# A change to a kernel

A Trainium2 kernel in raw Bass. Each change is traced through the code before it is run; then its result is given, and at the end why.

## The inputs

From the reference program:

~~~python
D_MODEL = 1024
BATCH = 1
SEQ = 512
DEPTH = 2
DEC_BATCH = 8
DEC_SEQ = 4
PAST_LEN = 2048
PAGE_SIZE = 128
HEAD_DIM = 64
EPS = 1e-6
ROPE_THETA = 10000.0
NEG_INF = -1e30
BIG = 1e9
FOX_HEADS = 8
FOX_WIDTH = FOX_HEADS * HEAD_DIM
FOX_QBLOCK = 128
FOX_GATE_BIAS = 4.0
POOL_WINDOWS = (2, 4, 8, 16)
POOL_GROUPS = len(POOL_WINDOWS)
POOL_WIDTH = D_MODEL - FOX_WIDTH
POOL_GROUP_CH = POOL_WIDTH // POOL_GROUPS
POOL_BUF = max(POOL_WINDOWS) - 1
AB_IN = 3 * FOX_WIDTH + FOX_HEADS + POOL_WIDTH
NSA_HEADS = D_MODEL // HEAD_DIM
NSA_KV_HEADS = 4
NSA_KV_WIDTH = NSA_KV_HEADS * HEAD_DIM
NSA_BRANCHES = 3
NSA_IN = NSA_HEADS * HEAD_DIM + 6 * NSA_KV_WIDTH + NSA_BRANCHES * NSA_HEADS
CMP_BLOCK = 32
CMP_STRIDE = 16
CMP_HIDDEN = 256
SEL_BLOCK = 64
SEL_TOPK = 16
WINDOW = 512
NSA_QBLOCK = 32
D_FF = ((8 * D_MODEL + 3 * 256 - 1) // (3 * 256)) * 256
N_AB = (DEPTH + 1) // 2
N_NSA = DEPTH // 2
kernel_name = 'fox_pool_nsa_adaln_decoder_step'
~~~

The reference program's inputs, by name, type and shape:

~~~text
x_prompt: float32 [1, 512, 1024]
x_sample: float32 [8, 4, 1024]
cache_fox_k: float32 [1, 160, 128, 8, 64]
cache_fox_v: float32 [1, 160, 128, 8, 64]
cache_fox_logf: float32 [1, 160, 128, 8]
state_pool: float32 [1, 8, 15, 512]
cache_nsa_kc: float32 [1, 160, 128, 4, 64]
cache_nsa_vc: float32 [1, 160, 128, 4, 64]
cache_nsa_ks: float32 [1, 160, 128, 4, 64]
cache_nsa_vs: float32 [1, 160, 128, 4, 64]
state_nsa_kw: float32 [1, 8, 512, 4, 64]
state_nsa_vw: float32 [1, 8, 512, 4, 64]
page_table: int32 [8, 16]
c_prompt: float32 [1, 1024]
c_sample: float32 [8, 1024]
w_mod: float32 [2, 1024, 6144]
b_mod: float32 [2, 6144]
norm_mix: float32 [2, 1024]
norm_ffn: float32 [2, 1024]
w_up: float32 [2, 1024, 5632]
w_down: float32 [2, 2816, 1024]
ab_w_in: float32 [1, 1024, 2056]
ab_b_fgate: float32 [1, 8]
ab_q_norm: float32 [1, 64]
ab_k_norm: float32 [1, 64]
ab_pool_map: float32 [1, 4, 128, 128]
ab_pool_scale: float32 [1, 512]
ab_w_out: float32 [1, 1024, 1024]
nsa_w_in: float32 [1, 1024, 2608]
nsa_b_gate: float32 [1, 48]
nsa_q_norm: float32 [1, 64]
nsa_k_norm: float32 [1, 3, 64]
nsa_cmp_pos_k: float32 [1, 32, 64]
nsa_cmp_w1_k: float32 [1, 2048, 256]
nsa_cmp_w2_k: float32 [1, 256, 64]
nsa_cmp_pos_v: float32 [1, 32, 64]
nsa_cmp_w1_v: float32 [1, 2048, 256]
nsa_cmp_w2_v: float32 [1, 256, 64]
nsa_w_out: float32 [1, 1024, 1024]
~~~

## The kernel

This version passes the check below. Parts that the changes do not touch are left out, as marked.

~~~python
from contextlib import ExitStack, contextmanager
import numpy as np
import concourse.bass as bass
from concourse import mybir
F32 = mybir.dt.float32
I32 = mybir.dt.int32
U32 = mybir.dt.uint32
F32R = mybir.dt.float32r
ALU = mybir.AluOpType
ACT = mybir.ActivationFunctionType
AX = mybir.AxisListType
ds = bass.ds
P = 128
D = 1024
KD = D // P
TP = 512
NB = 8
TS = 4
NS = NB * TS
NT = TP + NS
HALF = NT // 2
PT_TILES = TP // P
PAST = 2048
PAGE = 128
HD = 64
# ... lines 26 to 29 left out
FH = 8
DFF = 2816
KF = DFF // P
NSA_BR = 3
# ... lines 34 to 37 left out
NCMP_P = TP // STRIDE - 1
# ... lines 39 to 46 left out
FIRST = 94000
CONST = 6 * P + 2 * NT + 4 * RUN + PT_TILES * NCMP_P + 1 + NSEL + NS + 1
def meal_tile(tile):
    return tile[:, 0:512], tile[:, 512:].rearrange("p (s n) -> p s n", n=2048)
def take(engine, semaphore, value=1):
    engine.wait_ge(semaphore, value)
    engine.sem_clear(semaphore)
class Chain:
    def __init__(self, engine, semaphore):
        self.engine, self.semaphore = engine, semaphore
    def __call__(self, instruction):
        instruction.then_inc(self.semaphore, 1)
        self.engine.wait_ge(self.semaphore, 1)
        self.engine.sem_clear(self.semaphore)
class Kernel:
    def __init__(self, nc, ins, outs):
        self.nc, self.i, self.o = nc, ins, outs
        self.top = ExitStack()
        self.stages = 0
        self.ended = []
    @contextmanager
    def stage(self):
        nc = self.nc
        self.flush()
        self.stages += 1
        number = self.stages
        semaphores, made = ExitStack(), []
        with ExitStack() as held:
            def sb(name, shape, dt=F32):
                return held.enter_context(nc.sbuf_tensor(f"{name}_{number}", shape, dt))
            def sem(name):
                made.append(semaphores.enter_context(nc.semaphore(f"{name}_{number}")))
                return made[-1]
            yield sb, sem
        self.ended.append((semaphores, made))
    def flush(self):
        made = [s for _, m in self.ended for s in m]
# ... lines 84 to 97 left out
    def keep(self, name, shape, dt=F32):
        return self.top.enter_context(self.nc.sbuf_tensor(name, shape, dt))
    def setup(self, early_sem):
        nc, i = self.nc, self.i
        self.ps = self.top.enter_context(nc.psum_tensor("ps", [P, 8, 512], F32))
        ps = self.ps
# ... lines 104 to 108 left out
        self.ident, self.bd, self.rot, self.after, self.dmask = (part(P) for _ in range(5))
# ... lines 110 to 120 left out
        self.X = self.keep("X", [P, KD, NT])
        self.H = self.keep("H", [P, KD, NT])
# ... lines 123 to 127 left out
        self.root = self.beyond("Rfirst", [P, NT], EARLY - 4 * NT)[:, :]
# ... lines 129 to 131 left out
        X, VT, CT, CN = self.X, self.VT, self.CT, self.CN
        with self.stage() as (sb, sem):
# ... lines 134 to 137 left out
            silu, tr, xev, dc, vectors = sem("silu"), sem("tr"), sem("xev"), sem("dc"), sem("vectors")
            sums = {x: sem("x_" + x) for x in ("sq", "added")}
            root = dict(V=sb("V", [P, NT])[:, :], S=sb("S", [P, NT])[:, :], R=self.root, sem={x: sem("n_" + x) for x in ("ms", "v", "ln", "r")})
# ... lines 141 to 227 left out
    def beyond(self, name, shape, pad):
        with ExitStack() as held:
            if pad:
                held.enter_context(self.nc.sbuf_tensor(name + "_pad", [P, pad // 4], F32))
            return held.enter_context(self.nc.sbuf_tensor(name, shape, F32))
    def mod_work(self, name, sem, MR, W, rounds, banks):
        d = dict(rounds=rounds, banks=banks, slots=W.shape[1], W=W, MR=MR)
        d["full"] = [sem(f"{name}_full{n}") for n in range(d["slots"])]
        return d | {x: sem(f"{name}_{x}") for x in ("used", "rows", "turned", "added")}
# ... lines 237 to 266 left out
    def norm_tiles(self, sb, sem, l, which, spare, root=None):
        mod = self.mod
        if root is None:
            S, V, R = spare + [sb(x, [P, NT])[:, :] for x in ("S", "V", "R")[len(spare):]]
        else:
            S, V, R = None, None, root
        n = dict(V=V, R=R, S=S, A=sb("A", [P, KD, 9]), sem={x: sem("n_" + x) for x in self.NORM_SEMS})
        n["sh"] = mod[:, l, 24 * which:24 * which + 8, :]
        n["sc"] = mod[:, l, 24 * which + 8:24 * which + 16, :]
        n["gain"] = self.VT[:, 96 + 16 * which + 8 * l:96 + 16 * which + 8 * l + 8]
        return n
    SQUARES, SUM = 6, 7
    def square(self, act, n, k):
        if k >= 2:
            act.wait_ge(n["added"], k - 1)
        self.nc.scalar.activation(self.H[:, self.SQUARES if k else self.SUM, :], self.X[:, k, :], ACT.Square).then_inc(n["sq"], 1)
    def add_square(self, dve, link, n, k):
        dve.wait_ge(n["sq"], k + 1)
        link(self.nc.vector.tensor_tensor(self.H[:, self.SUM, :], self.H[:, self.SUM, :], self.H[:, self.SQUARES, :], ALU.add))
        dve.sem_inc(n["added"], 1)
    def root_act(self, act, n):
        nc, s = self.nc, n["sem"]
# ... lines 289 to 292 left out
    def root_pe(self, pe, n):
        for half in range(2):
            last = self.nc.tensor.matmul(self.ps[:, half, 0:HALF], self.ones, self.H[:, self.SUM, half * HALF:(half + 1) * HALF], start=True, stop=True)
        last.then_inc(n["sem"]["ms"], 1)
    def root_dve(self, dve, link, n, meanwhile):
        s, V = n["sem"], n["V"]
        dve.wait_ge(s["ms"], 1)
        link(self.nc.vector.tensor_scalar(V.rearrange("p (h n) -> p h n", h=2), self.ps[:, 0:2, 0:HALF], 1.0 / D, EPS, ALU.mult, ALU.add))
        dve.sem_inc(s["v"], 1)
# ... lines 302 to 308 stand in the diff
        act.wait_ge(s["decode"], 1)
        nc.scalar.copy(XH[:, :, TP:NT], H[:, :, TP:NT]).then_inc(s["x_high"], 1)
        for k in range(KD):
            act.wait_ge(s["h"], k + 1)
# ... lines 313 to 318 stand in the diff
    def norm_pe(self, pe, n, meal=None):
        for q in range(meal[1], meal[2]) if meal else ():
            self.mod_bite(pe, meal[0], q)
        if n["V"] is not None:
            self.root_pe(pe, n)
# ... lines 324 to 328 left out
    def norm_dve(self, dve, link, n, XH, XL, cut_first, meal=None):
        nc, ps, X, H, s = self.nc, self.ps, self.X, self.H, n["sem"]
# ... lines 331 to 343 left out
        def low(k):
            dve.wait_ge(s["x_high"], k + 2)
            nc.vector.scalar_tensor_tensor(XL[:, k, 0:TP], H[:, k, 0:TP], sh[:, k, 0:1], XH[:, k, 0:TP].bitcast(F32),
                                           ALU.add, ALU.subtract).then_inc(s["x_cut"], 1)
        for k in range(KD):
            nc.vector.scalar_tensor_tensor(H[:, k, 0:TP], X[:, k, 0:TP], A[:, k, 0:1], R[:, 0:TP], ALU.mult, ALU.mult).then_inc(s["h"], 1)
            if k == 0:
                dve.wait_ge(s["x_high"], 1)
                nc.vector.tensor_tensor(XL[:, :, TP:NT], H[:, :, TP:NT], XH[:, :, TP:NT].bitcast(F32), ALU.subtract).then_inc(s["x_cut"], 1)
# ... lines 353 to 357 left out
    def split(self, link, hi, lo, values):
        link(self.nc.vector.tensor_copy(hi, values))
        return self.nc.vector.tensor_tensor(lo, values, hi.bitcast(F32), ALU.subtract)
    def product(self, banks, w_hi, w_lo, x_hi, x_lo, first, last):
        for w, x, start, stop in ((w_hi, x_hi, first, False), (w_hi, x_lo, False, False), (w_lo, x_hi, False, last)):
# ... lines 363 to 369 stand in the diff
        raw_slots = 2 if K == KD else 1
# ... lines 371 to 377 stand in the diff
            free = [sem(f"w_free{s}") for s in range(raw_slots)]
            cut = [sem(f"w_cut{s}") for s in range(2)]
            used = [sem(f"w_used{s}") for s in range(2)]
            done = [sem(f"mm_done{m}") for m in range(2)]
            pfree = [sem(f"ps_free{m}") for m in range(2)]
            dc, x_high, x_cut, slices = sem("dc"), sem("x_high"), sem("x_cut"), sem("w_slices")
            GROUPS = [range(a, min(a + 4, KL)) for a in range(0, KL, 4)]
            if beside:
                beside.tiles(sb, sem, n_)
            sums = {x: sem("x_" + x) for x in ("new", "sq", "added")} if squares else None
            with nc.Block() as block:
                @block.sync
                def _(sp):
                    def load(j, part):
                        s = part % raw_slots
                        sp.dma_start(RAW[:, s, :, :], w[part * KL * P:(part + 1) * KL * P, ds(j * 256, 256)]
                                     .rearrange("(k p) n -> p k n", p=P)).then_inc(full[s], 16)
                    for s in range(raw_slots):
                        sp.sem_inc(free[s], 1)
# ... lines 397 to 419 left out
                            pe.wait_ge(n_["sem"]["x_cut"], k + 2)
# ... lines 421 to 463 left out
                def _(act):
# ... lines 465 to 468 left out
                    for k in range(0 if norm or made else K):
                        nc.scalar.copy(XH[:, k, :], x[:, k, :]).then_inc(x_high, 1)
                    for j in range(blocks):
                        for m in range(2 if residual is None else 0):
                            take(act, done[m])
                            if m == 1:
                                act.sem_inc(used[1], 1)
                            nc.scalar.copy(out[:, 2 * j + m, :].rearrange("p (h n) -> p h n", h=2),
                                           ps[:, 2 * m:2 * m + 2, 0:HALF]).then_inc(pfree[m], 1)
                        for m in range(2 if squares else 0):
                            act.wait_ge(sums["new"], 2 * j + m + 1)
                            self.square(act, sums, 2 * j + m)
                        if beside:
                            beside.scalar(act, j)
# ... lines 483 to 488 stand in the diff
                            dve.wait_ge(first[1], 16)
                        else:
                            take(dve, full[0], 16)
                        for ks in GROUPS:
# ... lines 493 to 498 stand in the diff
                        s = part % raw_slots
                        take(dve, full[s], 16)
                        take(dve, used[part])
                        link(self.split(link, WH[:, part, :, :], WL[:, part, :, :], RAW[:, s, :, :]))
                        dve.sem_inc(cut[part], 1)
                        dve.sem_inc(free[s], 1)
                    def add_block(c):
                        X, l, g = self.X, *residual
                        for m in range(2):
                            take(dve, done[m])
                            if m == 1:
                                dve.sem_inc(used[1], 1)
                            chunk = 2 * c + m
                            if squares and chunk >= 2:
                                self.add_square(dve, link, sums, chunk - 1)
                            gate = self.mod[:, l, ds(chunk + g, 1), 0:1].rearrange("p a b -> p (a b)")
                            gate_s = self.mod[:, l, ds(chunk + g, 1), 1:9].rearrange("p a b -> p (a b)")
                            for a, b, bank in ((0, HALF, 0), (HALF, TP, 1)):
                                xc = X[:, ds(chunk, 1), a:b].rearrange("p a n -> p (a n)")
                                nc.vector.scalar_tensor_tensor(xc, ps[:, 2 * m + bank, 0:b - a], gate, xc, ALU.mult, ALU.add)
                            link(nc.vector.tensor_tensor(tmp[:, :].rearrange("p (b t) -> p b t", b=NB),
                                                         ps[:, 2 * m + 1, TP - HALF:HALF].rearrange("p (b t) -> p b t", b=NB),
                                                         gate_s.unsqueeze(2).to_broadcast([P, NB, TS]), ALU.mult))
                            xs = X[:, ds(chunk, 1), TP:NT].rearrange("p a n -> p (a n)")
                            link(nc.vector.tensor_tensor(xs, xs, tmp[:, :], ALU.add))
                            dve.sem_inc(pfree[m], 1)
                            if squares:
# ... lines 526 to 531 stand in the diff
                            add_block(c)
                        if beside:
                            beside.vector(dve, link, c)
                    dve.sem_inc(used[1], 1)
                    if norm:
# ... lines 537 to 663 stand in the diff
            Y = sb("Y", [P, 5, D])
            tr, ev, st = sem("tr"), sem("ev"), sem("y_stored")
            with nc.Block() as block:
                @block.tensor
                def _(pe):
# ... lines 669 to 678 left out
                def _(dve):
                    for t in range(5):
                        w = P if t < 4 else NS
                        for half in range(2):
                            dve.wait_ge(tr, 2 * t + half + 1)
                            nc.vector.tensor_copy(Y[0:w, t, half * 512:(half + 1) * 512], ps[0:w, (2 * t + half) % 8, :]).then_inc(ev, 1)
# ... lines 685 to 688 left out
                        sp.dma_start(self.o["y_prompt"][0, t * P:(t + 1) * P, :], Y[:, t, :]).then_inc(st, 16)
                    sp.wait_ge(ev, 10)
                    sp.dma_start(self.o["y_sample"].rearrange("b t d -> (b t) d"), Y[0:NS, 4, :]).then_inc(st, 16)
                    sp.wait_ge(st, 80)
def newton(nc, link, r, v, t):
# ... lines 694 to 699 stand in the diff
        self.sums = PT[:, 9, :]
        self.XF, self.L, self.A, self.M = (PT[0:FH, n, :] for n in (10, 11, 12, 13))
        self.G = PT[:, 14:16, :].rearrange("p c n -> p (c n)")[:, 0:NB * PAGE].rearrange("p (b t) -> p b t", b=NB)
    def tiles(self, sb, sem, norm):
        self.norm = norm["sem"]
# ... lines 705 to 709 left out
    def load(self, sp):
        sp.dma_start(self.WF[:, :, :], self.k.i["ab_w_in"][:, 2048:2056].rearrange("(k p) n -> p k n", p=P)).then_inc(self.w_in, 16)
        sp.dma_start(self.FB[:, :], self.k.i["ab_b_fgate"].rearrange("o (h x) -> (o h) x", x=1)).then_inc(self.w_in, 16)
# ... lines 713 to 723 left out
        nc, ps, k_ = self.k.nc, self.k.ps, self.k
# ... lines 725 to 747 left out
        nc, ps = self.k.nc, self.k.ps
# ... lines 749 to 757 left out
    def vector(self, dve, link, j):
        nc, ps, k = self.k.nc, self.k.ps, self.k
        XF, A, L, M, NC, EP, G, TOT, LT = self.XF, self.A, self.L, self.M, self.NC, self.EP, self.G, self.TOT, self.LT
# ... lines 761 to 798 left out
class Gates:
    M = NSA_BR * 16
    def __init__(self, kernel, GT, GB):
        self.k, self.GT, self.GB = kernel, GT, GB
    def tiles(self, sb, sem, norm):
        self.norm = norm["sem"]
        self.WG, self.BG, self.G, self.DG = sb("WG", [P, KD, self.M]), sb("BG", [self.M, 1]), sb("G", [self.M, NT]), sb("DGt", [self.M, self.M, NS])
        self.w_in, self.nb, self.pre, self.ex, self.g, self.tr, self.mm = (sem("bg_" + n) for n in ("w_in", "nb", "pre", "ex", "g", "tr", "mm"))
    def load(self, sp):
        sp.dma_start(self.WG[:, :, :], self.k.i["nsa_w_in"][:, 2560:2560 + self.M].rearrange("(k p) n -> p k n", p=P)).then_inc(self.w_in, 16)
        sp.dma_start(self.BG[:, :], self.k.i["nsa_b_gate"].rearrange("o (h x) -> (o h) x", x=1)).then_inc(self.w_in, 16)
# ... lines 810 to 813 left out
    def tensor(self, pe, j):
        nc, ps, M = self.k.nc, self.k.ps, self.M
# ... lines 816 to 823 left out
        if j == 4:
# ... lines 825 to 829 left out
            flat = self.DG[:, :, :].rearrange("p c n -> p (c n)")
# ... lines 831 to 839 left out
    def vector(self, dve, link, j):
        nc, ps, M, G = self.k.nc, self.k.ps, self.M, self.G
# ... lines 842 to 851 left out
        if j == 5:
            dve.wait_ge(self.tr, 1)
            link(nc.vector.tensor_copy(self.GT[:, :, :], ps[:, 7, 0:PT_TILES * M].rearrange("p (t c) -> p t c", c=M)))
            first = self.GT[:, 0, :].rearrange("p (h r) -> p h r", r=NSA_BR)[:, :, 0]
# ... lines 856 to 858 left out
class Mixers(Kernel):
    def head_norm(self, PT, tiles, rope, loads=None, meal=None):
        nc, ps, CT = self.nc, self.ps, self.CT
# ... lines 862 to 866 left out
        with self.stage() as (sb, sem):
            SQ = sb("SQ", [P, RING, NT])
            V, R, T = sb("V", [P, NT]), sb("R", [P, NT]), sb("T", [P, NT])
            SUM, SPREAD, SAME = sb("SUM", [P, J, 32]), sb("SPREAD", [P, J, P]), sb("SAMEh", [P, 32])
            if rope:
                ROT, TA, TB = sb("ROT", [P, len(gains), P]), sb("TA", [P, 3, NT]), sb("TB", [P, 2, NT])
            made, sq, summed, v, ln, r, root, turned, b_done, rows, spread, scaled, added, dc = (sem("hn_" + n) for n in (
# ... lines 874 to 876 left out
            def halves(x):
                return x.rearrange("p (h n) -> p h n", h=2)
            with nc.Block() as block:
# ... lines 880 to 896 left out
                def _(pe):
                    def sums(j):
# ... lines 899 to 989 left out
    def to_tokens(self, PT, first, n, TOK, ring):
        nc, ps = self.nc, self.ps
        with self.stage() as (sb, sem):
# ... lines 993 to 998 left out
            def copy(engine, start):
                for u in range(start, len(units), 2):
                    t, q = units[u]
                    w = P if t < 4 else NS
                    engine.wait_ge(tr, u + 1)
                    dst, src = TOK[0:w, t, q * 512:(q + 1) * 512], ps[0:w, u % ring, :]
                    if start == 0:
                        nc.scalar.copy(dst, src).then_inc(ev[0], 1)
                    else:
                        nc.vector.tensor_copy(dst, src).then_inc(ev[1], 1)
# ... lines 1009 to 1024 left out
    def store_tokens(self, sp, TOK, stores, st):
        o, count = self.o, 0
        for name, c, width, row in stores:
            sp.dma_start(o[name + "_p"][0, 0].rearrange("(t p) h d -> p t (h d)", p=P), TOK[:, 0:4, c:c + width]).then_inc(st, 16)
            rows = o[name + "_s"][0].rearrange("b t h d -> b t (h d)")
# ... lines 1030 to 1037 left out
        nc, ps, i, o, H = self.nc, self.ps, self.i, self.o, self.H
# ... lines 1039 to 1135 left out
class PastAttention:
    R, PAGES, QUARTERS, SLOTS, BY_SP, FIRST = FH * TS, PAST // PAGE, 4, 7, 2, 5
    S, TURN, OUT, STATS = 4, 5, 6, 7
    SPREAD, SUM, NEW = 128, 129, 192
    def __init__(self, kernel, sb, sem, PT, TOK, NC, EP, first, stored, valued):
        R = self.R
        self.rows_free = ((stored, 64), (valued, 1))
        self.rows = TOK[:, 0:PT_TILES, :].rearrange("p t c -> p (t c)").rearrange("p (s a f) -> p s a f", s=2, a=self.QUARTERS)
        self.k, self.PT, self.NC, self.EP, self.first = kernel, PT, NC, EP, first
# ... lines 1145 to 1152 left out
        self.LEAST, self.ROW, self.W = sb("LEAST", [1, R]), sb("ROW", [1, P]), sb("W", [P, 3])
# ... lines 1154 to 1156 left out
        self.sp_full, self.pool_full = ([sem(f"fd_{n}_full{s}") for s in range(self.SLOTS)] for n in ("sp", "pool"))
        self.used, self.queries, self.scores, self.maxima, self.probs = (sem("fd_" + n) for n in ("used", "queries", "scores", "maxima", "probs"))
        self.turned, self.turned_out, self.new_turned, self.new_out, self.pv, self.o_out, self.o_turned, self.heads_out = (sem("fd_" + n) for n in (
            "turned", "turned_out", "new_turned", "new_out", "pv", "o_out", "o_turned", "heads_out"))
        self.m_turned, self.row_ready, self.row_exp, self.spread, self.weighed, self.summed, self.share_read, self.dc = (sem("fd_" + n) for n in (
            "m_turned", "row_ready", "row_exp", "spread", "weighed", "summed", "share_read", "dc"))
# ... lines 1163 to 1169 left out
    def load(self, engine, parity, k):
        kind, b, n = self.groups[k]
        if k >= self.SLOTS:
            engine.wait_ge(self.used, k - self.SLOTS + 1)
        elif k >= self.FIRST:
            for signal, value in self.rows_free:
                engine.wait_ge(signal, value)
        pages = self.k.i["cache_fox_k"] if kind == "k" else self.k.i["cache_fox_v"][0].rearrange("n t h d -> n t (h d)")
        for a in range(parity, self.QUARTERS, 2):
            at = b * self.PAGES + self.PER * a + n
            page = engine.value_load(self.k.pages[0:1, at:at + 1], min_val=0, max_val=self.k.n_pages - 1)
            engine.dma_start(self.slot(k)[:, a, :], pages[ds(page, 1), :, :].rearrange("a p f -> p (a f)")).then_inc(
                (self.pool_full if parity and k >= self.BY_SP else self.sp_full)[k % self.SLOTS], 16)
    def sp(self, sp, store):
        at = CONST + self.PAGES * self.R
# ... lines 1185 to 1211 left out
        nc, ps, R, PER, QUARTERS = self.k.nc, self.k.ps, self.R, self.PER, self.QUARTERS
        S, TURN, OUT, STATS = self.S, self.TURN, self.OUT, self.STATS
# ... lines 1214 to 1302 left out
        nc, ps = self.k.nc, self.k.ps
# ... lines 1304 to 1338 left out
        nc, ps, H, R = self.k.nc, self.k.ps, self.k.H, self.R
        QUARTERS, PT, QBA, SAME, NM, RS, SN, ROW, LEAST, W, O = self.QUARTERS, self.PT, self.QBA, self.SAME, self.NM, self.RS, self.SN, self.ROW, self.LEAST, self.W, self.O
        link = Chain(dve, self.dc)
# ... lines 1342 to 1415 left out
    def prompt_tiles(self, sb, sem, n_units, key_slots, fixed=None):
        T = dict(QS=sb("QS", [P, 4, TP], F32R), P3=sb("P3", [P, 4, TP]), PTB=sb("PTB", [P, 3, PT_TILES, P]),
                 NM=sb("NM", [P, n_units]), RC=sb("RC", [P, 2, PT_TILES]), O=sb("O", [P, 2, PT_TILES, P]), T=sb("T", [P, 2, PT_TILES, HD]),
                 PC=sb("PC", [P, 3, P]))
# ... lines 1420 to 1424 left out
    def prompt_attention(self, T, sems, groups, heads, keysets, outs, setup_dve, store, beside=None, values_act=None):
        nc, ps = self.nc, self.ps
# ... lines 1427 to 1439 left out
        place = {n: s for s, (kind, n) in enumerate(items) if kind == "unit"}
        out_place = {c: s for s, (kind, c) in enumerate(items) if kind == "out"}
        made = [sum(1 for kind, _ in items[:s] if kind) for s in range(len(items) + 1)]
# ... lines 1443 to 1453 left out
        for k, K in enumerate(keysets):
# ... lines 1455 to 1507 left out
                            pe.wait_ge(sems["added"], adds[done])
# ... lines 1509 to 1589 left out
                link = Chain(dve, sems["dc"])
# ... lines 1591 to 1629 left out
                            link(nc.vector.tensor_tensor(share, share, G["gate"], ALU.mult))
# ... lines 1631 to 1636 left out
                                dve.wait_ge(sems["added"], adds[g] - 2)
# ... lines 1638 to 1657 left out
                            pool.wait_ge(sems["added"], summed)
# ... lines 1659 to 1671 left out
                            pool.wait_ge(sems["added"], summed)
# ... lines 1673 to 1675 left out
                        nc.gpsimd.tensor_tensor(dst, dst, T2[:, adds[g] % 2, :, :], ALU.add).then_inc(sems["added"], 1)
# ... lines 1677 to 1681 left out
        nc, H = self.nc, self.H
# ... lines 1683 to 1733 left out
        keep = 512 - TS
# ... lines 1735 to 1742 left out
        nc, ps = self.nc, self.ps
# ... lines 1744 to 1836 left out
            dve.sem_inc(s["gh"], 1)
    def cmp_out(self, pe, s, c, v, n):
        nc, ps = self.nc, self.ps
# ... lines 1840 to 1854 left out
        nc, ps, n = self.nc, self.ps, TP // STRIDE
# ... lines 1856 to 1891 left out
        nc, H = self.nc, self.H
# ... lines 1893 to 1930 left out
        nc, ps, i = self.nc, self.ps, self.i
# ... lines 1932 to 1940 left out
        order = {job: n for n, job in enumerate(jobs)}
# ... lines 1942 to 1948 left out
        RAW = KS[:, :, :, :].rearrange("p s n f -> p s (n f)")
# ... lines 1950 to 2158 left out
        nc, ps, i, H = self.nc, self.ps, self.i, self.H
# ... lines 2160 to 2554 left out
    half = HD // 2
# ... lines 2556 to 2615 left out
~~~

## The check

Each version is built for the chip and then run in the instruction-level simulator with its race detector on. The run must end, and the outputs must be finite and agree with the reference within bounds. A version can fail by a data race, a semaphore race, a deadlock, NaN or inf, wrong values, a read of memory that it has not written, or a refusal by the build. The simulator fills memory that was never written with NaN and refuses most reads of bytes that still belong to an earlier tile.

## Change 1, to the kernel above

~~~diff
--- before.py
+++ after.py
@@ -302,7 +302,7 @@
         meanwhile()
         dve.wait_ge(s["r"], 1)
         newton(self.nc, link, n["R"], V, n["S"])
-    def norm_act(self, act, n, XH, keep, meal=None):
+    def norm_act(self, act, n, XH, keep, meal=None, between={}):
         nc, H, s = self.nc, self.H, n["sem"]
         if n["V"] is not None:
             self.root_act(act, n)
@@ -313,6 +313,8 @@
             nc.scalar.activation(XH[:, k, 0:TP], H[:, k, 0:TP], ACT.Identity, bias=n["sh"][:, k, 0:1]).then_inc(s["x_high"], 1)
             if meal and k == 1 and meal[3] == KD:
                 self.mod_rows(act, meal[0], meal[3] // KD - 1)
+            if k in between:
+                between[k]()
         for k in range(KD if keep else 0):
             act.wait_ge(s["x_cut"], k + 2)
             nc.scalar.activation(H[:, k, 0:TP], H[:, k, 0:TP], ACT.Identity, bias=n["sh"][:, k, 0:1]).then_inc(s["kept"], 1)
@@ -363,7 +365,7 @@
             for n in range(2):
                 mm = self.nc.tensor.matmul(self.ps[:, banks + n, 0:HALF], w, x[:, n * HALF:(n + 1) * HALF], start=start, stop=stop)
         return mm
-    def linear(self, name, w, K, blocks, x=None, out=None, residual=None, norm=None, first=None, meal=None, more=None, beside=None, squares=False, root=None):
+    def linear(self, name, w, K, blocks, x=None, out=None, residual=None, norm=None, first=None, meal=None, more=None, beside=None, squares=False, root=None, into=None):
         nc, ps = self.nc, self.ps
         KL = K // 2
         made = isinstance(x, tuple)
@@ -371,7 +373,8 @@
         with self.stage() as (sb, sem):
             RAW = sb("RAW" + name, [P, raw_slots, KL, 256])
             WH, WL = sb("WH" + name, [P, 2, KL, 256], F32R), sb("WL" + name, [P, 2, KL, 256], F32R)
-            XH, XL = x if made else (sb("XH" + name, [P, K, NT], F32R), sb("XL" + name, [P, K, NT], F32R))
+            XH = x[0] if made else sb("XH" + name, [P, K, NT], F32R)
+            XL = x[1] if made else sb("XL" + name, [P, K, NT], F32R) if into is None else into
             tmp = sb("tmp" + name, [P, NS])
             n_ = self.norm_tiles(sb, sem, *norm, [out[:, 2 * blocks - x, :] for x in (1, 2, 3)], root) if norm else None
             full = [sem(f"w_full{s}") for s in range(raw_slots)]
@@ -483,6 +486,10 @@
                 @block.vector
                 def _(dve):
                     link = Chain(dve, dc)
+                    def cut_x(ks):
+                        for k in ks:
+                            dve.wait_ge(x_high, k + 1)
+                            nc.vector.tensor_tensor(XL[:, k, :], x[:, k, :], XH[:, k, :].bitcast(F32), ALU.subtract).then_inc(x_cut, 1)
                     def cut_first():
                         raw = first[0] if first else RAW[:, 0, :, :]
                         if first:
@@ -493,6 +500,8 @@
                             k = slice(ks[0], ks[-1] + 1)
                             link(self.split(link, WH[:, 0, k, :], WL[:, 0, k, :], raw[:, k, :]))
                             dve.sem_inc(slices, 1)
+                            if into is not None:
+                                cut_x(ks)
                         if not first:
                             dve.sem_inc(free[0], 1)
                     def cut_weights(part):
@@ -526,6 +535,8 @@
                                 dve.sem_inc(sums["new"], 1)
                     def round_(c, more):
                         cut_weights(1)
+                        if into is not None and c == 0:
+                            cut_x(range(KL, K))
                         if more:
                             cut_weights(0)
                         if residual is not None:
@@ -537,127 +548,132 @@
                         self.norm_dve(dve, link, n_, XH, XL, cut_first, meal)
                     else:
                         cut_first()
-                    for k in range(0 if norm or made else K):
-                        dve.wait_ge(x_high, k + 1)
-                        nc.vector.tensor_tensor(XL[:, k, :], x[:, k, :], XH[:, k, :].bitcast(F32), ALU.subtract).then_inc(x_cut, 1)
+                    if not (norm or made) and into is None:
+                        cut_x(range(K))
                     for c in range(blocks):
                         round_(c, c + 1 < blocks)
                     if squares:
                         self.add_square(dve, link, sums, KD - 1)
     def swiglu(self, l, meal=None, more=None):
         nc, ps, H = self.nc, self.ps, self.H
-        up = self.i["w_up"][l].rearrange("(k p) (u n) -> p k u n", p=P, u=2)
+        up = self.i["w_up"][l].rearrange("(k p) (u n) -> p u k n", p=P, u=2)
         down = self.i["w_down"][l]
-        with self.stage() as (sb_a, sem_a):
-            GH, GL = sb_a("GH", [P, KF, NT], F32R), sb_a("GL", [P, KF, NT], F32R)
+        with self.stage() as (_, sem_a):
             DOWN = H[:, :, :].rearrange("p k n -> p (k n)")[:, 0:KF // 2 * 256].rearrange("p (k n) -> p k n", k=KF // 2)
             down_in = sem_a("down_in")
             with self.stage() as (sb, sem):
-                RAW, WH, WL = sb("RAWup", [P, 2, KD, P]), sb("WHup", [P, 2, KD, P], F32R), sb("WLup", [P, 2, KD, P], F32R)
+                G = sb("G", [P, KF, NT])
+                SG = sb("SG", [P, NT])[:, :]
+                n_ = self.norm_tiles(sb, sem, l, 1, [SG])
+                E, S = sb("Eup", [P, 3, HALF])[:, :, :], sb("Sup", [P, 4, 4 * P])[:, :, :]
+                TH, TL = sb("THup", [P, 3, 4, HALF], F32R)[:, :, :, :], sb("TLup", [P, 3, 4, HALF], F32R)[:, :, :, :]
+                WH, WL = sb("WHup", [P, 8, 4, P], F32R)[:, :, :, :], sb("WLup", [P, 8, 4, P], F32R)[:, :, :, :]
                 XH, XL = sb("XHup", [P, KD, NT], F32R), sb("XLup", [P, KD, NT], F32R)
-                SG = sb("SG", [P, NT])
-                n_ = self.norm_tiles(sb, sem, l, 1, [SG[:, :]])
-                full = [sem(f"up_w_full{u}") for u in range(2)]
-                free = [sem(f"up_w_free{u}") for u in range(2)]
-                cut = [sem(f"up_w_cut{u}") for u in range(2)]
-                w_used = sem("up_w_used")
-                gate_done = [sem(f"gate_done{s}") for s in range(2)]
-                up_done = [sem(f"up_done{s}") for s in range(2)]
-                silu_done, silu_used, dc = sem("silu_done"), sem("silu_used"), sem("dc")
-                used = [sem(f"pair_used{s}") for s in range(2)]
+                seven = Seven(self, sem, "up", WH, WL, S, E, XH, XL, TH, TL,
+                              [G[:, a:a + 4, :].rearrange("p c n -> p (c n)") for a in (KF - 4, KF - 8)])
+                silu, used = sem("up_silu"), seven.used
                 with nc.Block() as block:
                     @block.sync
                     def _(sp):
-                        def load(c, u):
-                            sp.dma_start(RAW[:, u, :, :], up[:, :, u, ds(c * P, P)]).then_inc(full[u], 16)
                         for u in range(2):
-                            load(0, u)
+                            seven.load(sp, u, up)
                         if more:
                             more(sp)
-                        with sp.Fori(1, KF) as c:
-                            for u in range(2):
-                                take(sp, free[u])
-                                load(c, u)
+                        for u in range(2, KF):
+                            seven.load(sp, u, up)
+                        sp.wait_ge(seven.free, KF)
                         sp.dma_start(DOWN, down[0:KF // 2 * P, 0:256].rearrange("(k p) n -> p k n", p=P)).then_inc(down_in, 16)
                     @block.tensor
                     def _(pe):
-                        def chunk(s, u, k):
-                            return self.product(4 * s + 2 * u, WH[:, u, k, :], WL[:, u, k, :], XH[:, k, :], XL[:, k, :], k == 0, k == KD - 1)
-                        def pair(s):
-                            take(pe, used[s])
-                            for u, done in ((0, gate_done), (1, up_done)):
-                                take(pe, cut[u])
-                                for k in range(KD):
-                                    last = chunk(s, u, k)
-                                last.then_inc(done[s], 1)
                         self.norm_pe(pe, n_, meal)
-                        take(pe, used[0])
-                        for u in range(2):
-                            take(pe, cut[u])
+                        pe.wait_ge(seven.cut, 1)
                         for k in range(KD):
                             pe.wait_ge(n_["sem"]["x_cut"], k + 2)
-                            for u, done in ((0, gate_done), (1, up_done)):
-                                last = chunk(0, u, k)
-                                if k == KD - 1:
-                                    last.then_inc(done[0], 1)
+                            last = seven.eight(0, k)
                             if k == 3:
                                 self.norm_turn(pe, meal)
-                        pair(1)
-                        with pe.Fori(1, KF // 2) as j:
-                            for s in range(2):
-                                pair(s)
+                        last.then_inc(seven.done, 1)
+                        if meal:
+                            pe.wait_ge(meal[0]["added"], 1)
+                        pe.wait_ge(seven.cut, 2)
+                        for k in range(KD):
+                            last = seven.eight(1, k, (0,))
+                        last.then_inc(seven.done, 1)
+                        for k in range(KD):
+                            last = seven.eight(1, k, (1,))
+                        last.then_inc(seven.done, 1)
+                        for u in range(2, KF):
+                            seven.products(pe, u)
                     @block.scalar
                     def _(act):
-                        act.sem_inc(silu_used, 1)
-                        self.norm_act(act, n_, XH, False, meal)
-                        with act.Fori(0, KF // 2) as j:
-                            for s in range(2):
-                                take(act, gate_done[s])
-                                act.sem_inc(w_used, 1)
-                                take(act, silu_used)
-                                nc.scalar.activation(SG[:, :].rearrange("p (h n) -> p h n", h=2), ps[:, 4 * s:4 * s + 2, 0:HALF],
-                                                     ACT.Silu).then_inc(silu_done, 1)
+                        def gate(u):
+                            if u < 2:
+                                act.wait_ge(seven.done, 1 + u)
+                                if u == 1:
+                                    act.wait_ge(used, 1)
+                                nc.scalar.activation(SG.rearrange("p (h n) -> p h n", h=2), ps[:, 4 * u:4 * u + 2, 0:HALF], ACT.Silu).then_inc(silu, 1)
+                            else:
+                                act.wait_ge(seven.sums, 3 * (u - 1))
+                                nc.scalar.activation(SG, SG, ACT.Silu).then_inc(silu, 1)
+                        self.norm_act(act, n_, XH, True, meal, {2: lambda: seven.high_eight(act, 0), 5: lambda: seven.high_eight(act, 1)})
+                        gate(0)
+                        seven.high_sums_of_x(act, (0, 1))
+                        seven.high_first(act, 2)
+                        seven.high_mid(act, 2)
+                        seven.high_sums_of_x(act, (2, 3))
+                        gate(1)
+                        seven.high_end(act, 2)
+                        for u in range(2, KF):
+                            seven.high_last(act, u)
+                            seven.keep_first(act, u)
+                            if u + 1 < KF:
+                                seven.high_first(act, u + 1)
+                            seven.keep_rest(act, u)
+                            if u + 1 < KF:
+                                seven.high_mid(act, u + 1)
+                                seven.high_end(act, u + 1)
+                            gate(u)
                     @block.vector
                     def _(dve):
-                        link = Chain(dve, dc)
-                        def cut_weights(u):
-                            take(dve, full[u], 16)
-                            if u == 0:
-                                take(dve, w_used)
-                            link(self.split(link, WH[:, u, :, :], WL[:, u, :, :], RAW[:, u, :, :]))
-                            dve.sem_inc(cut[u], 1)
-                            dve.sem_inc(free[u], 1)
+                        link = Chain(dve, seven.dc)
                         def cut_first():
-                            for u in range(2):
-                                take(dve, full[u], 16)
-                                link(self.split(link, WH[:, u, :, :], WL[:, u, :, :], RAW[:, u, :, :]))
-                                dve.sem_inc(cut[u], 1)
-                                dve.sem_inc(free[u], 1)
-                        def pair(c, s):
-                            gh, gl = (g[:, ds(c, 1), :].rearrange("p a n -> p (a n)") for g in (GH, GL))
-                            take(dve, silu_done)
-                            halves = SG[:, :].rearrange("p (h n) -> p h n", h=2)
-                            link(nc.vector.tensor_tensor(halves, halves, ps[:, 4 * s + 2:4 * s + 4, 0:HALF], ALU.mult))
-                            dve.sem_inc(used[s], 1)
-                            link(self.split(link, gh, gl, SG[:, :]))
-                            dve.sem_inc(silu_used, 1)
-                        def round_(j, more):
-                            for s in range(2):
-                                if s == 0 or more:
-                                    cut_weights(0)
-                                take(dve, up_done[s])
-                                if s == 0 or more:
-                                    cut_weights(1)
-                                pair(2 * j + s, s)
-                        dve.sem_inc(used[0], 1)
+                            seven.cut_eight(dve, link)
+                        def up_times_gate(u):
+                            dve.wait_ge(silu, u + 1)
+                            if u < 2:
+                                dve.wait_ge(seven.done, 1 if u == 0 else 3)
+                                nc.vector.tensor_tensor(G[:, u, :].rearrange("p (h n) -> p h n", h=2), SG.rearrange("p (h n) -> p h n", h=2),
+                                                        ps[:, 4 * u + 2:4 * u + 4, 0:HALF], ALU.mult).then_inc(used, 1)
+                            else:
+                                dve.wait_ge(seven.done, seven.after(u, 6))
+                                nc.vector.tensor_tensor(G[:, u, HALF:NT], SG[:, HALF:NT], G[:, u, HALF:NT], ALU.mult)
+                                nc.vector.tensor_tensor(G[:, u, 0:HALF], SG[:, 0:HALF], ps[:, 4 * (u % 2), 0:HALF], ALU.mult).then_inc(used, 1)
                         self.norm_dve(dve, link, n_, XH, XL, cut_first, meal)
-                        if meal:
-                            dve.wait_ge(meal[0]["added"], 1)
-                        dve.sem_inc(used[1], 1)
-                        with dve.Fori(0, KF // 2 - 1) as j:
-                            round_(j, True)
-                        round_(KF // 2 - 1, False)
-            self.linear("dn", down, KF, 4, (GH, GL), residual=(l, 40), first=(DOWN, down_in), squares=(l == 0))
+                        seven.low_eight(dve)
+                        seven.sums_of_x(dve, link, n_["sem"]["kept"])
+                        up_times_gate(0)
+                        seven.low_sums_of_x(dve, (0, 1))
+                        seven.sums_of_w(dve, link, 2)
+                        seven.low_first(dve, 2)
+                        seven.low_mid(dve, 2)
+                        seven.low_sums_of_x(dve, (2, 3))
+                        seven.low_end(dve, 2)
+                        for u in range(2, KF):
+                            up_times_gate(u - 1)
+                            if u + 1 < KF:
+                                seven.sums_of_w(dve, link, u + 1)
+                            seven.low_last(dve, u)
+                            if u + 1 < KF:
+                                seven.low_first(dve, u + 1)
+                                seven.low_mid(dve, u + 1)
+                            seven.add_right(dve, u, SG[:, HALF:NT], G[:, u, HALF:NT])
+                            if u + 1 < KF:
+                                seven.low_end(dve, u + 1)
+                            seven.add_left(dve, u, SG[:, 0:HALF])
+                        up_times_gate(KF - 1)
+            with self.stage() as (sb, _):
+                GL = sb("GL", [P, KF, NT], F32R)
+                self.linear("dn", down, KF, 4, G, residual=(l, 40), first=(DOWN, down_in), squares=(l == 0), into=GL)
     def finish(self):
         nc, ps, X = self.nc, self.ps, self.X
         with self.stage() as (sb, sem):
@@ -694,6 +710,173 @@
     link(nc.vector.tensor_tensor(t, r, r, ALU.mult))
     link(nc.vector.scalar_tensor_tensor(t, t, -0.5, v, ALU.mult, ALU.mult))
     link(nc.vector.scalar_tensor_tensor(r, t, 1.5, r, ALU.add, ALU.mult))
+class Seven:
+    A11, A12, S1, A22, S2, S4, S3 = range(7)
+    PLACES = 4, 7, 5, 6
+    def __init__(self, kernel, sem, name, WH, WL, S, E, XH, XL, TH, TL, slots):
+        self.k, self.nc, self.ps = kernel, kernel.nc, kernel.ps
+        self.WH, self.WL, self.S, self.E, self.XH, self.XL, self.TH, self.TL = WH, WL, S, E, XH, XL, TH, TL
+        H = kernel.H[:, :, :].rearrange("p k n -> p (k n)")
+        self.slots = [x[:, 0:2048].rearrange("p (u k n) -> p u k n", u=2, k=KD) for x in slots + [H[:, 0:2048], H[:, 2048:4096]]]
+        self.full = [sem(f"{name}_w_full{s}") for s in range(2)]
+        self.free, self.high, self.cut, self.summed, self.done, self.kept, self.sums, self.used, self.x_sums, self.x_high, self.x_cut, self.dc = (
+            sem(f"{name}_{x}") for x in ("w_free", "w_high", "w_cut", "w_summed", "done", "kept", "sums", "used", "x_sums", "x_sums_high", "x_sums_cut", "dc"))
+    def raw(self, u):
+        return self.slots[u % 2 + (2 if u >= 4 else 0)]
+    def after(self, u, i):
+        return 3 + 7 * (u - 2) + i + 1
+    def half(self, X, k, h):
+        return X[:, 4 * k:4 * k + 4, h * HALF:(h + 1) * HALF]
+    def load(self, sp, u, w):
+        if u in (4, 5):
+            sp.wait_ge(self.x_cut, 4)
+        elif u >= 2:
+            sp.wait_ge(self.free, u - 1)
+        for a in range(2):
+            sp.dma_start(self.raw(u)[:, a, :, :], w[:, a, :, u * P:(u + 1) * P]).then_inc(self.full[u % 2], 16)
+    def raw_there(self, engine, u):
+        engine.wait_ge(self.full[u % 2], 32 * (u // 2 + 1))
+    def eight(self, u, k, rows=(0, 1)):
+        for a in rows:
+            place = 2 * a + k // 4 if u == 0 else self.PLACES[2 * a + k // 4]
+            last = self.k.product(4 * u + 2 * a, self.WH[:, place, k % 4, :], self.WL[:, place, k % 4, :], self.XH[:, k, :], self.XL[:, k, :],
+                                  k == 0, k == KD - 1)
+        return last
+    def operand(self, X, T, i):
+        return (self.half(X, 0, 0), T[:, 0], T[:, 1], self.half(X, 1, 1), T[:, 2], self.half(X, 1, 0), self.half(X, 0, 1))[i]
+    def products(self, pe, u):
+        bank = 4 * (u % 2)
+        order = ((self.A11, 0, True), (self.S1, 2, True), (self.S2, 0, False), (self.S4, 2, False), (self.S3, 0, False), (self.A12, 1, True), (self.A22, 0, False))
+        for i, (w, b, start) in enumerate(order):
+            if i == 0:
+                pe.wait_ge(self.used, u - 1)
+            if i in (0, 1, 3, 5):
+                pe.wait_ge(self.cut, 2 + 4 * (u - 2) + (1, 2, 0, 3, 0, 4)[i])
+            if i in (2, 3, 4):
+                pe.wait_ge(self.kept, 3 * (u - 2) + i - 1)
+            if i == 6:
+                pe.wait_ge(self.sums, 3 * (u - 2) + 2)
+            if u == 2 and i in (1, 2, 4, 6):
+                pe.wait_ge(self.x_cut, (0, 1, 2, 0, 3, 0, 4)[i])
+            xh, xl = self.operand(self.XH, self.TH, i), self.operand(self.XL, self.TL, i)
+            for k in range(4):
+                for n, (wt, x) in enumerate(((self.WH, xh), (self.WH, xl), (self.WL, xh))):
+                    last = self.nc.tensor.matmul(self.ps[:, bank + b, 0:HALF], wt[:, w, k, :], x[:, k, :], start=start and k == 0 and n == 0,
+                                                 stop=k == 3 and n == 2, skip_group_check=True)
+            last.then_inc(self.done, 1)
+    def eighth(self, W, a):
+        return (W[:, 4:8:3] if a == 0 else W[:, 5:7]).rearrange("p s k n -> p s (k n)")
+    def raw_parts(self, u, a):
+        return self.raw(u)[:, a].rearrange("p (s k) n -> p s (k n)", s=2)
+    def cut_eight(self, dve, link):
+        self.raw_there(dve, 0)
+        for a in range(2):
+            link(self.nc.vector.tensor_copy(self.WH[:, 2 * a:2 * a + 2].rearrange("p s k n -> p s (k n)"), self.raw_parts(0, a)))
+            link(self.nc.vector.tensor_tensor(self.WL[:, 2 * a:2 * a + 2].rearrange("p s k n -> p s (k n)"), self.raw_parts(0, a),
+                                              self.WH[:, 2 * a:2 * a + 2].rearrange("p s k n -> p s (k n)").bitcast(F32), ALU.subtract))
+        dve.sem_inc(self.cut, 1)
+        dve.sem_inc(self.free, 1)
+    def high_eight(self, act, a):
+        if a == 0:
+            self.raw_there(act, 1)
+        self.nc.scalar.copy(self.eighth(self.WH, a), self.raw_parts(1, a)).then_inc(self.high, 1)
+    def low_eight(self, dve):
+        for a in range(2):
+            dve.wait_ge(self.high, a + 1)
+            last = self.nc.vector.tensor_tensor(self.eighth(self.WL, a), self.raw_parts(1, a), self.eighth(self.WH, a).bitcast(F32), ALU.subtract)
+        last.then_inc(self.cut, 1)
+        dve.sem_inc(self.free, 1)
+    def x_sum(self, t):
+        return self.half(self.k.H, *((0, 0), (1, 1), (0, 1), (1, 0))[t])
+    def x_part(self, X, T, t):
+        return T[:, t] if t < 3 else self.half(X, 0, 1)
+    def sums_of_x(self, dve, link, kept):
+        t1, t2, t3, t4 = (self.x_sum(t) for t in range(4))
+        v = self.nc.vector
+        dve.wait_ge(kept, 4)
+        link(v.tensor_tensor(t1, t3, t1, ALU.subtract))
+        dve.sem_inc(self.x_sums, 1)
+        dve.wait_ge(kept, KD)
+        v.tensor_tensor(t3, t2, t3, ALU.subtract)
+        link(v.tensor_tensor(t2, t2, t1, ALU.subtract))
+        dve.sem_inc(self.x_sums, 1)
+        v.tensor_tensor(t4, t4, t2, ALU.subtract).then_inc(self.x_sums, 1)
+    def high_sums_of_x(self, act, which):
+        for t in which:
+            act.wait_ge(self.x_sums, (1, 2, 3, 3)[t])
+            if t == 3:
+                act.wait_ge(self.done, 3)
+            self.nc.scalar.copy(self.x_part(self.XH, self.TH, t), self.x_sum(t)).then_inc(self.x_high, 1)
+    def low_sums_of_x(self, dve, which):
+        for t in which:
+            dve.wait_ge(self.x_high, t + 1)
+            self.nc.vector.tensor_tensor(self.x_part(self.XL, self.TL, t), self.x_sum(t), self.x_part(self.XH, self.TH, t).bitcast(F32),
+                                         ALU.subtract).then_inc(self.x_cut, 1)
+    def block(self, u, a, k):
+        return self.raw(u)[:, a, 4 * k:4 * k + 4].rearrange("p k n -> p (k n)")
+    def sums_of_w(self, dve, link, u):
+        S, v = self.S, self.nc.vector
+        self.raw_there(dve, u)
+        v.tensor_tensor(S[:, 3], self.block(u, 0, 0), self.block(u, 1, 0), ALU.subtract)
+        link(v.tensor_tensor(S[:, 0], self.block(u, 1, 0), self.block(u, 1, 1), ALU.add))
+        link(v.tensor_tensor(S[:, 1], S[:, 0], self.block(u, 0, 0), ALU.subtract))
+        v.tensor_tensor(S[:, 2], self.block(u, 0, 1), S[:, 1], ALU.subtract).then_inc(self.summed, 1)
+    def flat(self, W, at):
+        return W[:, at].rearrange("p s k n -> p s (k n)")
+    FIRST, MID, END, LAST = slice(0, 1), slice(2, 5, 2), slice(5, 7), slice(1, 4, 2)
+    def last_raw(self, u):
+        return self.raw(u)[:, :, 4:8].rearrange("p a k n -> p a (k n)")
+    def free_of(self, u, i):
+        return self.after(u - 1, i) if u > 2 else (1, None, 2, None, 3, None, 1)[i]
+    def high_first(self, act, u):
+        self.raw_there(act, u)
+        act.wait_ge(self.done, self.free_of(u, 0))
+        self.nc.scalar.copy(self.WH[:, self.A11].rearrange("p k n -> p (k n)"), self.block(u, 0, 0)).then_inc(self.high, 1)
+    def high_mid(self, act, u):
+        act.wait_ge(self.summed, u - 1)
+        act.wait_ge(self.done, self.free_of(u, 2))
+        self.nc.scalar.copy(self.flat(self.WH, self.MID), self.S[:, 0:2]).then_inc(self.high, 1)
+    def high_end(self, act, u):
+        act.wait_ge(self.done, self.free_of(u, 4))
+        self.nc.scalar.copy(self.flat(self.WH, self.END), self.S[:, 2:4]).then_inc(self.high, 1)
+    def high_last(self, act, u):
+        act.wait_ge(self.done, self.free_of(u, 6))
+        self.nc.scalar.copy(self.flat(self.WH, self.LAST), self.last_raw(u)).then_inc(self.high, 1)
+    def low_first(self, dve, u):
+        dve.wait_ge(self.high, 2 + 4 * (u - 2) + 1)
+        self.nc.vector.tensor_tensor(self.WL[:, self.A11].rearrange("p k n -> p (k n)"), self.block(u, 0, 0),
+                                     self.WH[:, self.A11].rearrange("p k n -> p (k n)").bitcast(F32), ALU.subtract).then_inc(self.cut, 1)
+    def low_mid(self, dve, u):
+        dve.wait_ge(self.high, 2 + 4 * (u - 2) + 2)
+        self.nc.vector.tensor_tensor(self.flat(self.WL, self.MID), self.S[:, 0:2], self.flat(self.WH, self.MID).bitcast(F32), ALU.subtract).then_inc(self.cut, 1)
+    def low_end(self, dve, u):
+        dve.wait_ge(self.high, 2 + 4 * (u - 2) + 3)
+        self.nc.vector.tensor_tensor(self.flat(self.WL, self.END), self.S[:, 2:4], self.flat(self.WH, self.END).bitcast(F32), ALU.subtract).then_inc(self.cut, 1)
+    def low_last(self, dve, u):
+        dve.wait_ge(self.high, 2 + 4 * (u - 2) + 4)
+        self.nc.vector.tensor_tensor(self.flat(self.WL, self.LAST), self.last_raw(u), self.flat(self.WH, self.LAST).bitcast(F32), ALU.subtract).then_inc(self.cut, 1)
+        dve.sem_inc(self.free, 1)
+    def bank(self, u, b):
+        return self.ps[:, 4 * (u % 2) + b, 0:HALF]
+    def keep_first(self, act, u):
+        act.wait_ge(self.done, self.after(u, 0))
+        if u > 2:
+            act.wait_ge(self.sums, 3 * (u - 2))
+        self.nc.scalar.copy(self.E[:, 0], self.bank(u, 0)).then_inc(self.kept, 1)
+    def keep_rest(self, act, u):
+        act.wait_ge(self.done, self.after(u, 1))
+        self.nc.scalar.copy(self.E[:, 1], self.bank(u, 2)).then_inc(self.kept, 1)
+        act.wait_ge(self.done, self.after(u, 2))
+        self.nc.scalar.copy(self.E[:, 2], self.bank(u, 0)).then_inc(self.kept, 1)
+    def add_right(self, dve, u, upper, lower):
+        dve.wait_ge(self.kept, 3 * (u - 2) + 3)
+        dve.wait_ge(self.done, self.after(u, 3))
+        self.nc.vector.tensor_tensor(upper, self.E[:, 2], self.bank(u, 2), ALU.add).then_inc(self.sums, 1)
+        dve.wait_ge(self.done, self.after(u, 4))
+        self.nc.vector.tensor_tensor(lower, self.E[:, 1], self.bank(u, 0), ALU.add).then_inc(self.sums, 1)
+    def add_left(self, dve, u, upper):
+        dve.wait_ge(self.done, self.after(u, 5))
+        self.nc.vector.tensor_tensor(upper, self.E[:, 0], self.bank(u, 1), ALU.add).then_inc(self.sums, 1)
 class Forget:
     def __init__(self, kernel, PT, NC, EP):
         self.k, self.PT, self.NC, self.EP = kernel, PT, NC, EP
~~~

### Trace

1. The diff, in order.
- `norm_act` gains `between`, callbacks run after chunk k.
- `linear` gains `into`. XL may be a caller's tile, and `cut_x` is interleaved with weight cutting (`x_high`, `x_cut`).
- `swiglu` gets new tiles G, E, S, TH, TL, and WH, WL in a new shape. `Seven` does chunks 2..21 with seven half-size products each. Banks are 0-2 or 4-6, and 0-7 for u = 0, 1.
- Raw weight slots are G[18:22], G[14:18], H[0:2048] and H[2048:4096]. `Seven`'s semaphores are `full[0..1]`, `free`, `high`, `cut`, `summed`, `done`, `kept`, `sums`, `used`, `x_sums`, `x_high`, `x_cut`, `dc`.
- The down projection takes G as x and GL as `into`.

2. Space per partition. G 47872, SG 2176, V and R 4352, A 288, E 3264, S 8192, TH+TL 26112, WH+WL 32768, XH+XL 34816: total 159840 bytes. The old layout held GH+GL 95744, weights 24576, XH+XL 34816, SG, V, R and A 6816: 161952. The new peak is smaller.

3. Is G still intact when the down projection reads it? G is the first tile of the inner stage, and the outer stage allocates no SBUF. GL is the first tile after G is released and has the same 47872 bytes, so under stack allocation it lies exactly over G. The tiles of `linear` lie above it. `cut_x` writes `XL[:, k, :]` from `x[:, k, :]` at the same elements, after `x_high >= k + 1` shows that ScalarE has read chunk k. The overlay is in place and closes. `beyond` already returns handles after their release. The PE lines of `linear` are left out. DVE's `cut_x(range(KL, K))` follows `cut_weights(1)`, whose `used[1]` token is given by `dve.sem_inc(used[1], 1)` beforehand, so no printed cycle arises.

4. Algebra. S[0]=A21+A22, S[1]=S[0]-A11, S[2]=A12-S[1], S[3]=A11-A21. t1=B12-B11, t3=B22-B12, t2=B22-t1, t4=B21-t2. Bank 0 takes A11·B11 (kept in E0), then +S2·T2 (kept in E2), then +S3·T3, read with E1 as lower right, then +A22·t4 as lower left. Bank 2 takes S1·T1 (E1), then +S4·B22, read with E2 as upper right. Bank 1 takes A12·B21, read with E0. These are the four Winograd results. MID, places 2 and 4, receives S[0:2]. END, places 5 and 6, receives S[2:4]. LAST, places 1 and 3, receives A12 and A22. They match the constants.

5. Weight place reuse. For u=2, place 0 waits `done >= 1`. Places 2 and 4 wait 2, places 5 and 6 wait 3, and 1 and 3 wait 1. Chunk 1 uses 4, 7 for gate (done 2) and 5, 6 for up (done 3). At u=3, `free_of(3, 6)` is after(2,6)=10, the last product of chunk 2. At u=21 it is after(20,6)=136. All close.

6. PSUM. `products(2)` waits `used >= 1`, which follows both readers of banks 0-3. Product 2 waits kept 1, product 3 kept 2, product 4 kept 3. Product 6 waits sums 2 before bank 0 is written again. `add_left` reads bank 1 while PE writes bank 0. At u=4, `used >= 3` follows the last read of chunk 2. No bank is shared at once.

7. Deadlock at u=2. DVE's `low_mid(3)` needs high 8. ScalarE gives it after `keep_rest(2)`, which needs done 6, and that needs cut 4 and kept 1, both given earlier. `low_end(3)` needs high 9, given after done 8, which needs kept 3. Neither depends on a later DVE step. Chunk 21 skips the u+1 parts on both engines. No cycle.

8. Slot release: `low_last` ends in `.then_inc(self.cut, 1)` and then a bare `dve.sem_inc(self.free, 1)`. `low_eight` does the same. Does `free` show that the raw slot was read? Other printed increments of this sort after DVE work that must be finished follow a `link`. By the Trainium skill's PSUM page, a sequencer-only instruction waits only for dispatch of prior work, not completion. `load(3)` waits `free >= 2` and overwrites slot 1, which `low_eight` may still be reading. This is a possible data race if `sem_inc` is such an instruction; its lowering is not printed.

9. Raw loads and `full`. Each load adds 32 to `full[u % 2]`, and `raw_there(u)` waits 32·(u//2+1). Can two loads on one semaphore be in flight?
- load(2) on full[0] waits free 1, after raw 0 was awaited.
- load(4) waits `x_cut >= 4`. DVE reaches that in `low_sums_of_x(dve, (2, 3))`, after `sums_of_w(dve, link, 2)` awaited full[0] >= 64. Ordered.
- load(3) on full[1] waits free 2. load(5) waits only `x_cut >= 4`. Before x_cut 4, DVE has awaited raw 0 and raw 2, and ScalarE raw 1 and raw 2. The first `raw_there(3)` calls are in `sums_of_w(dve, link, 3)` and `high_first(act, 3)`, both after the x sums.

So load(3) and load(5) may both be in flight on full[1].

10. With numbers: full[1] is 32 after load(1). load(3) brings 32 more and load(5) 32 more. DVE and ScalarE wait for 64 to read raw(3). Partial increments of load(3) plus early ones of load(5) can make 64 while part of raw(3) is missing. The DMA page of the Trainium skill warns of exactly this: two DMAs in flight sharing a semaphore let a wait pass before the earlier one has landed, and DMAs through one queue do not complete in order. SP issues load(5) with no wait on load(3). Slots 1 and 3 differ in memory, so this is a fault of the semaphore count. No other printed line orders it.

11. Later pairs: load(6) waits free 5, given after `low_last(4)`, whose raw(4) was awaited. load(7) waits free 6 likewise. DOWN waits free 22, the last chunk's count. Only the pair 3 and 5 is open.

12. Remaining tiles. SG is rewritten by `gate(1)` after used 1, and by `add_right` after DVE's own previous product. E0 waits sums 3(u-2). S is rewritten after `low_end` saw the ScalarE copy. The H halves are fully read at x_cut 4. XH's half (0,1) waits done 3. All close.

13. Weighing: arithmetic, places, banks and space hold. The wait for 64 on full[1] can be met by increments of load(5), shown wholly by printed lines. The bare `free` increment is a second, earlier risk that rests on how `sem_inc` is modelled, and would be a data race. The forecast is a semaphore race on full[1]. A pass remains possible if the detector judges only the order that occurs.

Verdict before the run: it fails with a semaphore race (chance of passing: 34 in 100).

### Result

The version failed with a data race.

~~~text
RaceCondition: Single-core race (core 0)
WRITE(G_13) without proper synchronization with prior op READ(G_13) which is DVE instruction #491, but this WRITE is only synchronized with DVE instructions through #487. The current op is SDMA packets on HWDGE queue of SP (qSPDynamicHW) engines 0,1,2,3,4,5,6,7,8,9,10,11,12,13,14,15 (#240 on engine 0).
Prior Instruction I-12085 : DVE TensorTensor wait:S[up_w_high_13]>=1 out=[dt.float32r@WLup_13_set+2048:[[4096, 128], [1536, 2], [1, 512]]] in=[dt.float32@G_13_set+7616:[[11968, 128], [1, 1024]], dt.float32@WHup_13_set+2048:[[4096, 128], [1536, 2], [1, 512]]] op=AluOpType.subtract 
Current Instruction I-9396 :  SP DMACopy wait:S[up_w_free_13]>=2 out=[dt.float32@G_13_set+7616:[[11968, 128], [128, 8], [1, 128]]] in=[dt.float32@in_w_up_set+384:[[5632, 128], [720896, 8], [1, 128]]] queue=qSPDynamicHW mode=Copy oob_is_err=True cce_op=AluOpType.bypass single_packet=False ant_dge_precooked=True  update:S[up_w_full1_13]+=16
~~~

## Trying a fix

Step 8 found it: DVE #491 is `low_eight`'s second subtract, reading G_13 from 7616; SP's `up_w_free_13>=2` proves DVE only through #487. Waiting on `cut`, raised at completion, fits both bare increments. Step 10's shared-count slip on `full[1]` is mended by waiting before `load(5)`.

~~~diff
--- before.py
+++ after.py
@@ -582,5 +582,5 @@
                         for u in range(2, KF):
                             seven.load(sp, u, up)
-                        sp.wait_ge(seven.free, KF)
+                        seven.raw_read(sp, KF - 1)
                         sp.dma_start(DOWN, down[0:KF // 2 * P, 0:256].rearrange("(k p) n -> p k n", p=P)).then_inc(down_in, 16)
                     @block.tensor
@@ -720,6 +720,6 @@
         self.slots = [x[:, 0:2048].rearrange("p (u k n) -> p u k n", u=2, k=KD) for x in slots + [H[:, 0:2048], H[:, 2048:4096]]]
         self.full = [sem(f"{name}_w_full{s}") for s in range(2)]
-        self.free, self.high, self.cut, self.summed, self.done, self.kept, self.sums, self.used, self.x_sums, self.x_high, self.x_cut, self.dc = (
-            sem(f"{name}_{x}") for x in ("w_free", "w_high", "w_cut", "w_summed", "done", "kept", "sums", "used", "x_sums", "x_sums_high", "x_sums_cut", "dc"))
+        self.high, self.cut, self.summed, self.done, self.kept, self.sums, self.used, self.x_sums, self.x_high, self.x_cut, self.dc = (
+            sem(f"{name}_{x}") for x in ("w_high", "w_cut", "w_summed", "done", "kept", "sums", "used", "x_sums", "x_sums_high", "x_sums_cut", "dc"))
     def raw(self, u):
         return self.slots[u % 2 + (2 if u >= 4 else 0)]
@@ -731,10 +731,13 @@
         if u in (4, 5):
             sp.wait_ge(self.x_cut, 4)
+            self.raw_there(sp, u - 2)
         elif u >= 2:
-            sp.wait_ge(self.free, u - 1)
+            self.raw_read(sp, u - 2)
         for a in range(2):
             sp.dma_start(self.raw(u)[:, a, :, :], w[:, a, :, u * P:(u + 1) * P]).then_inc(self.full[u % 2], 16)
     def raw_there(self, engine, u):
         engine.wait_ge(self.full[u % 2], 32 * (u // 2 + 1))
+    def raw_read(self, engine, u):
+        engine.wait_ge(self.cut, u + 1 if u < 2 else 4 * u - 2)
     def eight(self, u, k, rows=(0, 1)):
         for a in rows:
@@ -776,5 +779,4 @@
                                               self.WH[:, 2 * a:2 * a + 2].rearrange("p s k n -> p s (k n)").bitcast(F32), ALU.subtract))
         dve.sem_inc(self.cut, 1)
-        dve.sem_inc(self.free, 1)
     def high_eight(self, act, a):
         if a == 0:
@@ -786,5 +788,4 @@
             last = self.nc.vector.tensor_tensor(self.eighth(self.WL, a), self.raw_parts(1, a), self.eighth(self.WH, a).bitcast(F32), ALU.subtract)
         last.then_inc(self.cut, 1)
-        dve.sem_inc(self.free, 1)
     def x_sum(self, t):
         return self.half(self.k.H, *((0, 0), (1, 1), (0, 1), (1, 0))[t])
@@ -856,5 +857,4 @@
         dve.wait_ge(self.high, 2 + 4 * (u - 2) + 4)
         self.nc.vector.tensor_tensor(self.flat(self.WL, self.LAST), self.last_raw(u), self.flat(self.WH, self.LAST).bitcast(F32), ALU.subtract).then_inc(self.cut, 1)
-        dve.sem_inc(self.free, 1)
     def bank(self, u, b):
         return self.ps[:, 4 * (u % 2) + b, 0:HALF]
~~~

`cut` reaches 1 and 2 after chunks 0 and 1, then 4u - 2 after `low_last(u)`: 14 releases raw 4 and 82 releases the last. Those counts include the completed reads. `load(5)` now follows full[1] at 64. Neither wait depends on a later load, so no cycle is added. The remaining risk is the overlay of GL on G and the left-out PE lines of `linear`, which the first fault hid; a pass is more likely than not. Chance of passing: 71 in 100.

The patched version failed with a data race.

~~~text
RaceCondition: Single-core race (core 0)
WRITE(Sup_13) without proper synchronization with prior op READ(Sup_13) which is DVE instruction #508, but this WRITE is only synchronized with DVE instructions through #503.
Prior Instruction I-12126 : DVE TensorTensor wait:S[up_w_high_13]>=5 out=[dt.float32r@WLup_13_set+2560:[[4096, 128], [1, 1024]]] in=[dt.float32@Sup_13_set+1024:[[2048, 128], [1, 1024]], dt.float32@WHup_13_set+2560:[[4096, 128], [1, 1024]]] op=AluOpType.subtract  update:S[up_w_cut_13]++1
Current Instruction I-12131 : DVE TensorTensor wait:S[up_w_full1_13]>=64 out=[dt.float32@Sup_13_set+1536:[[2048, 128], [1, 512]]] in=[dt.float32@G_13_set+7616:[[11968, 128], [1, 512]], dt.float32@G_13_set+8640:[[11968, 128], [1, 512]]] op=AluOpType.subtract 
~~~

### A second try, on top of the first

The race on G_13 is gone, and another that it hid shows. DVE #508 is `low_end(2)`: it waits high 5 and reads Sup_13 from 1024. The current operation is the first subtract of `sums_of_w(3)`, which writes `S[:, 3]` from 1536 before any `link`. DVE's waits prove only its work through #503, likely the subtract that raised `summed`; a wait for ScalarE's copy proves nothing of DVE's later read. A wait for `cut` 4(u - 1) - 3, which is 5 at u = 3, covers `low_mid` and `low_end` of the chunk before and therefore all of S. The same slip stands at chunk 21: `sums_of_w` and its links are skipped, so `add_right(21)` rewrites SG with no proof that `up_times_gate(20)` has read it. `used >= u` supplies that, for `add_left` too.

~~~diff
--- before.py
+++ after.py
@@ -818,4 +818,6 @@
     def sums_of_w(self, dve, link, u):
         S, v = self.S, self.nc.vector
+        if u > 2:
+            dve.wait_ge(self.cut, 4 * (u - 1) - 3)
         self.raw_there(dve, u)
         v.tensor_tensor(S[:, 3], self.block(u, 0, 0), self.block(u, 1, 0), ALU.subtract)
@@ -870,4 +872,5 @@
         self.nc.scalar.copy(self.E[:, 2], self.bank(u, 0)).then_inc(self.kept, 1)
     def add_right(self, dve, u, upper, lower):
+        dve.wait_ge(self.used, u)
         dve.wait_ge(self.kept, 3 * (u - 2) + 3)
         dve.wait_ge(self.done, self.after(u, 3))
~~~

Before `sums_of_w(u)`, `cut` has been raised exactly 2 + 4(u - 3) + 3 = 4u - 7 times, all by issued DVE work, so the wait is met and covers both reads of S. `used` is u after `up_times_gate(u - 1)`. Neither wait can deadlock. WL and E reuse is ordered through PE and ScalarE. What remains open is the in-place GL over released G and the left-out lines of `linear`; a pass is somewhat more likely than not. Chance of passing: 66 in 100.

The patched version passed the check.

The run confirms the waits on `cut`: both reported races are gone. The patch cures them, though no chip ran it. The waits on `used` and `full[1]` were not tested alone, and the latter gives up the overlap of `load(3)` and `load(5)`. The first try's "`low_eight`'s second subtract" is false: places 4 and 7 belong to `a == 0`, the first. In `sums_of_x` the subtract into t3, which reads t2, is still unlinked.

## Why change 1 failed

The Trainium skill's PSUM page gives the rule: a sequencer-only increment waits for dispatch, while one attached to an engine instruction fires on completion. In the replaced `swiglu` the same bare increment followed `link(self.split(...))`, and that link protected it. A chip could be harmed: the DMA may overwrite weights still being read. That was not run.

The second fault's rule comes from its message: program order on DVE alone did not count as proof that an earlier DVE read was over before an overlapping write. S is new in this change, so nothing protected it before. The check accepted the overwrite of t2 right after its unlinked reader, which names the same elements; the runs do not show why.

The trace in hindsight. Step 13 went wrong in the ranking. Step 8 had the exact pair, but called it dependent on how `sem_inc` is modelled. The skill sentence it cited and `Chain`, which waits before each such increment, were enough to rank it first: `load(3)` is issued before `load(5)`.

Step 11 closed `DOWN` on `free` 22 although `low_last` raises `free` in the same unsafe way, and `DOWN` overwrites the first H slot and the first 768 elements of the second. The loads from `load(6)` on rest on the same unsafe count, which step 11 did not say.

Step 12's "All close" was too generous, and the first try's run showed it for S: that `low_end` saw the ScalarE copy says nothing of `low_end`'s own read. `add_right` had the same kind of gap over SG in chunk 21; the patched version waits there, but no run reported it.

The shared count on `full[1]` in steps 9 and 10 holds by the code and the DMA page, but no run reported it. In the patched version `load(5)` waits for 64 on `full[1]`, so its increments come after those of `load(3)`.

To carry over. When a rewrite replaces a linked operation by one with `.then_inc` on another semaphore, check every bare `sem_inc` that follows: it frees a buffer safely only behind a wait of the engine that shows its last reader complete, or an explicit drain. Check also the engine's own later write into a tile that such an operation reads.
